# A change to a kernel

A Trainium2 kernel in raw Bass. Each change is traced through the code before it is run; then its result is given, and at the end why.

## The inputs

From the reference program:

~~~python
D_MODEL = 1024
BATCH = 1
SEQ = 1024
DEPTH = 1
DEC_BATCH = 8
DEC_SEQ = 1
PAST_LEN = 2048
PAGE_SIZE = 128
HEAD_DIM = 64
ATTN_WIDTH = D_MODEL // 2
N_HEADS = ATTN_WIDTH // HEAD_DIM
N_KV_HEADS = 2
Q_PER_KV = N_HEADS // N_KV_HEADS
KV_WIDTH = N_KV_HEADS * HEAD_DIM
WINDOW = 128
ROPE_THETA = 10000.0
LRU_WIDTH = D_MODEL - ATTN_WIDTH
LRU_HEADS = 8
LRU_BLOCK = LRU_WIDTH // LRU_HEADS
CONV_WIDTH = 4
LRU_C = 8.0
IN_WIDTH = ATTN_WIDTH + 2 * KV_WIDTH + 2 * LRU_WIDTH
SPLITS = [ATTN_WIDTH, ATTN_WIDTH + KV_WIDTH, ATTN_WIDTH + 2 * KV_WIDTH, ATTN_WIDTH + 2 * KV_WIDTH + LRU_WIDTH]
N_GROUPS = 4
EXPERTS_PER_GROUP = 8
TOP_K = 2
D_EXPERT = D_MODEL // 4
EPS = 1e-6
NEG_INF = -1e30
kernel_name = "hymba_rglru_swa_sink_hmoe_step"
~~~

The reference program's inputs, by name, type and shape:

~~~text
x_prompt: float32 [1, 1024, 1024]
x_sample: float32 [8, 1, 1024]
cache_k_win: float32 [1, 8, 128, 2, 64]
cache_v_win: float32 [1, 8, 128, 2, 64]
state_conv: float32 [1, 8, 3, 512]
state_lru_h: float32 [1, 8, 512]
ln1_g: float32 [1, 1024]
w_in: float32 [1, 1024, 1792]
w_conv: float32 [1, 4, 512]
b_conv: float32 [1, 512]
w_rg_a: float32 [1, 8, 64, 64]
b_rg_a: float32 [1, 512]
w_rg_x: float32 [1, 8, 64, 64]
b_rg_x: float32 [1, 512]
lru_lambda: float32 [1, 512]
attn_sinks: float32 [1, 8]
gn_attn: float32 [1, 512]
gn_lru: float32 [1, 512]
w_out: float32 [1, 1024, 1024]
ln2_g: float32 [1, 1024]
w_router_grp: float32 [1, 1024, 4]
b_router_grp: float32 [1, 4]
w_router_exp: float32 [1, 1024, 32]
b_router_exp: float32 [1, 32]
w_exp_gate: float32 [1, 4, 8, 1024, 256]
w_exp_up: float32 [1, 4, 8, 1024, 256]
w_exp_down: float32 [1, 4, 8, 256, 1024]
final_g: float32 [1024]
~~~

## The kernel

This version passes the check below. Parts that the changes do not touch are left out, as marked.

~~~python
from contextlib import ExitStack
import numpy as np
import concourse.bass as bass
from concourse import mybir
F32 = mybir.dt.float32
BF16 = mybir.dt.bfloat16
I32 = mybir.dt.int32
U32 = mybir.dt.uint32
ALU = mybir.AluOpType
ACT = mybir.ActivationFunctionType
AX_X = mybir.AxisListType.X
ds = bass.ds
P = 128
D_MODEL = 1024
KD = D_MODEL // P
SEQ = 1024
NDEC = 8
TOKENS = SEQ + NDEC
NPT = SEQ // P
NT = NPT + 1
# ... lines 21 to 26 left out
ATTN = N_HEADS * HEAD_DIM
KV = N_KV * HEAD_DIM
# ... lines 29 to 38 left out
NE = N_GROUPS * N_PER_GROUP
NR = N_GROUPS + NE
D_EXPERT = D_MODEL // 4
KF = D_EXPERT // P
TOPK = 2
CAP = P
SLOTS = 96
STRIP = 32
PER_E = SLOTS // STRIP
PER_R = P // STRIP
# ... lines 49 to 54 stand in the diff
GUW = KD * 2 * D_EXPERT
F_G, F_D = (NE - NG) % NG, (NE - ND) % ND
DNW = KF * D_MODEL
# ... lines 58 to 61 left out
GELU_A = 0.044715
C_W, C_B, C_BA, C_BX, C_LAM, C_GN, C_ST, C_H0 = 0, 4, 5, 6, 7, 8, 9, 33
# ... lines 64 to 70 stand in the diff
    def up(self):
        self.n += 1
        return 1
    def now(self):
        return self.base + self.n
    def at(self, base):
        self.base, self.n = base, 0
def build(nc, a):
# ... lines 79 to 84 stand in the diff
            return ctx.enter_context(nc.sbuf_tensor(name, shape, dt))
        def sem(name):
            return ctx.enter_context(nc.semaphore(name))
        class Region:
            def __init__(self, t):
                self.t, self.words, self.at = t, t.shape[-1], 0
            def cut(self, *shape):
                n = int(np.prod(shape))
                v = self.t[:, self.at:self.at + n]
                self.at += n
                assert self.at <= self.words, (self.at, self.words)
                if len(shape) == 2:
                    v = v.rearrange("p (a b) -> p a b", a=shape[0])
                if len(shape) == 3:
                    v = v.rearrange("p (a b c) -> p a b c", a=shape[0], b=shape[1])
                return v
            def phase(self, at=0):
                self.at = at
        PS = ctx.enter_context(nc.psum_tensor("PS", [P, 8, 512], F32))
        cst = sb("cst", [P, K_N])
# ... lines 105 to 107 left out
        g1 = sb("g1", [P, KD])
        gna = sb("gna", [P, NFT])
        sinkb = sb("sinkb", [P, N_HEADS])
        sinkc = sb("sinkc", [N_HEADS, 1])
        chp = sb("chp", [P, NFT, C_N])
        drv = sb("drv", [P, NFT, 4])
# ... lines 114 to 120 stand in the diff
        comb = sb("comb", [P, NT, 2])
        xin = sb("xin", [P, 2, D_MODEL])
        rot = sb("rot", [P, 2, ATTN + KV])
        smo = sb("smo", [P, NFT, O_N])
        ident = cst[:, K_ID:K_ID + P]
        upper = cst[:, K_UP:K_UP + P]
# ... lines 127 to 132 left out
        RB = Region(big[:, n_e + n_c:])
# ... lines 134 to 145 left out
        wgu = [big[:, i * GUW:(i + 1) * GUW] for i in range(2)]
# ... lines 147 to 162 left out
        RD = Region(sb("RD", [P, 9240])[:, :])
# ... lines 164 to 214 left out
        lev = RD.cut(MAXV, NE)
        lex = RD.cut(MAXV, NE)
# ... lines 217 to 223 stand in the diff
        RD.phase()
        RB.phase()
        yp = RB.cut(4, TOPK * D_MODEL)
        RD.phase()
        ob = RD.cut(2, D_MODEL)
        RD.phase(RD.words - D_MODEL)
# ... lines 230 to 240 stand in the diff
        cst_in = sem("cst_in")
        par_in = sem("par_in")
# ... lines 243 to 266 left out
        en_ok = sem("en_ok")
        kT_ok = sem("kT_ok")
# ... lines 269 to 275 stand in the diff
        rbc_ps = sem("rbc_ps")
        rbc_ok = sem("rbc_ok")
# ... lines 278 to 310 left out
        kwin_out = sem("kwin_out")
# ... lines 312 to 316 left out
        var2_ok = sem("var2_ok")
        rs2_ok = sem("rs2_ok")
# ... lines 319 to 325 stand in the diff
        top_ok = sem("top_ok")
        eexp_ok = sem("eexp_ok")
        M_ok = sem("M_ok")
        rk_ps = sem("rk_ps")
        idx_ok = sem("idx_ok")
# ... lines 331 to 336 stand in the diff
        xgT_ps = sem("xgT_ps")
        xga_ok = sem("xga_ok")
        xgd_ok = sem("xgd_ok")
        gu_ps = sem("gu_ps")
# ... lines 341 to 348 left out
        pidg_ok = sem("pidg_ok")
# ... lines 350 to 354 left out
        ob_ok = sem("ob_ok")
        gm0 = sem("gm0")
# ... lines 357 to 363 stand in the diff
        wxy_in = [sem("wxy_in0"), sem("wxy_in1")]
        xt_out = [sem("xt_out0"), sem("xt_out1")]
        scat = [sem("scat0"), sem("scat1")]
        gu_in = [sem("gu_in%d" % i) for i in range(NG)]
        dn_in = [sem("dn_in%d" % i) for i in range(ND)]
        f_done = sem("f_done")
        xg_in = [sem("xg_in0"), sem("xg_in1"), sem("xg_in2")]
# ... lines 371 to 374 left out
        def unit(n):
            return n, n % 2, n % 3, n // 2, n // 3
        def further(v):
            return v + NU, 0, 0, v + NU // 2, v + NU // 3
        def expert(r, j):
            return (PER_R * r + j) // PER_E
# ... lines 381 to 389 left out
        def alone(eng):
            eng.sem_inc(passed, 1)
        @block.sync
        def _(sp):
            def load_x(t, p, rows, sems):
                sp.dma_start(xin[0:rows, p, :], a["x"][ds(t * P, rows), :]).then_inc(sems[p], 16)
            load_x(0, 0, P, x_in)
            sp.dma_start(cst[:, 0:K_MASK], a["cst"][:, 0:K_MASK]).then_inc(id_in, 16)
# ... lines 398 to 401 left out
            sp.dma_start(cst[:, K_MASK:], a["cst"][:, K_MASK:]).then_inc(cst_in, 16)
# ... lines 403 to 421 left out
            sp.dma_start(a["p_k"], rot[:, 1, ATTN:]).then_inc(kwin_out, 16)
            sp.dma_start(a["p_v"], v_all[:, NPT, :]).then_inc(kwin_out, 16)
            sp.dma_start(a["s_k"][:, WINDOW - 1, :], rot[0:NDEC, 0, ATTN:]).then_inc(kwin_out, 16)
            sp.dma_start(a["s_v"][:, WINDOW - 1, :], v_all[0:NDEC, NT, :]).then_inc(kwin_out, 16)
# ... lines 426 to 440 left out
            load_x(NPT, 0, NDEC, x_in2)
            load_x(TURN[1], 1, P, x_in2)
            sp.wait_ge(lru_ok, NFT + 1)
# ... lines 444 to 450 stand in the diff
            def load_dn(e):
                sp.dma_start(wdn[e % ND], a["wexp"][e, :, GUW:]).then_inc(dn_in[e % ND], 16)
            sp.wait_ge(sa_pv, NDEC)
            sp.wait_ge(vnew_out, 16)
            sp.wait_ge(kwin_out, 64)
# ... lines 456 to 458 left out
            for i in range(NT):
                t, p = TURN[i], i % 2
                rows = P if t < NPT else NDEC
# ... lines 462 to 465 left out
                sp.dma_start(xtab[t * P:t * P + rows, :], xn[0:rows, p, :]).then_inc(xt_out[p], 16)
            sp.wait_ge(op_ps, 2 * NT)
            load_dn(1)
# ... lines 469 to 475 stand in the diff
            for r in range(NU):
                for e in range(NE):
                    if e + NG < NE and last_round(e) == r:
                        sp.wait_ge(gu_ps, r + 1)
                        load_gu(e + NG)
# ... lines 481 to 486 left out
            sp.wait_ge(gu_ps, last_round(NE - NG) + 1)
# ... lines 488 to 491 left out
            with sp.If(nv > 0):
                with sp.Fori(0, nv) as v:
                    e = sp.value_load(vtab[0:1, ds(v, 1)], min_val=0, max_val=NE - 1)
                    sp.wait_ge(f_done, v + 1)
                    sp.dma_start(wgu[F_G], a["wexp"][ds(e, 1), :, 0:GUW].rearrange("o p n -> (o p) n")).then_inc(gu_in[F_G], 16)
                    sp.dma_start(wdn[F_D], a["wexp"][ds(e, 1), :, GUW:].rearrange("o p n -> (o p) n")).then_inc(dn_in[F_D], 16)
# ... lines 498 to 501 left out
            def load_y(t):
                rows = rows_of(t)
# ... lines 504 to 507 left out
            for t in range(NT):
# ... lines 509 to 512 left out
                rows = rows_of(t)
                sp.dma_start(a["y"][t * P:t * P + rows, :], ob[0:rows, t % 2, :]).then_inc(o_out[t % 2], 16)
            sp.wait_ge(o_out[0], 16 * 5)
            sp.wait_ge(o_out[1], 16 * 4)
            sp.wait_ge(kwin_out, 64)
# ... lines 518 to 521 left out
        def _(pool):
# ... lines 523 to 527 left out
            pool.memset(v_all[:, 0, :], 0.0).then_inc(mem0, 1)
            pool.memset(mT_all[:, 0:NFT, SEQ:], 0.0).then_inc(mem0, 1)
# ... lines 530 to 543 stand in the diff
                root(rsx[:, t:t + 1], varx[:, t:t + 1], x_rstd)
# ... lines 545 to 551 left out
            pool.wait_ge(attn_ok, NPT)
# ... lines 553 to 573 left out
            def scatter(i):
                t, p = TURN[i], i % 2
                rows = P if t < NPT else NDEC
# ... lines 577 to 608 stand in the diff
                    pool.wait_ge(yo_out[p2], 16 * r2)
                nc.gpsimd.tensor_copy(pids[:, p2, :], lists[:, ds(col, 1), 1]).then_inc(pids_ok, 1)
# ... lines 611 to 613 left out
                alone(pool)
                pool.indirect_dma_start(ypair, bass.IndirectOffsetOnAxis(pids[:, p2, :].bitcast(U32), 0),
# ... lines 616 to 644 stand in the diff
                root(rs3[:, ds(t, 1)], ss3[:, ds(t, 1)], rs3_ok)
        @block.scalar
        def _(act):
            A = nc.scalar.activation
# ... lines 649 to 656 left out
            def softmax(b):
                act.wait_ge(nmax_ok, b + 1)
                A(es, dsink, ACT.Exp).then_inc(es_ok, 1)
                for h in range(N_HEADS):
                    e = E[:, h // 2, (h % 2) * 256:(h % 2 + 1) * 256]
                    A(e, e, ACT.Exp, bias=nm[:, h:h + 1], accum_out=rs[:, h:h + 1]).then_inc(exp_ok, 1)
            def evict_qkv(t):
# ... lines 664 to 667 left out
                if t < NPT:
                    A(u_sb[:, 0:ATTN], PS[:, 4, :], ACT.Copy, scale=rsx[:, t:t + 1])
                    A(u_sb[:, ATTN:], PS[:, 5, 0:KV], ACT.Copy, scale=rsx[:, t:t + 1]).then_inc(u_ok, 1)
                    A(v_all[:, t + 1, :], PS[:, 5, KV:2 * KV], ACT.Copy, scale=rsx[:, t:t + 1]).then_inc(v_ok, 1)
# ... lines 672 to 675 left out
                A(u_sb[0:NDEC, 3 * DQ:], PS[96:96 + NDEC, 4, 0:ATTN + KV - 3 * DQ], ACT.Copy, scale=r8).then_inc(u_ok, 1)
                A(v_all[0:NDEC, t + 1, :], PS[96:96 + NDEC, 4, ATTN + KV - 3 * DQ:DQ], ACT.Copy, scale=r8).then_inc(v_ok, 1)
            act.wait_ge(g1_in, 16)
            act.wait_ge(mem0, 7)
            def square_x(t):
# ... lines 681 to 683 left out
                A(junk[:, :], xin[:, t % 2, :], ACT.Square, accum_out=ssx[:, t:t + 1]).then_inc(x_sq, 1)
            def evict_q(t):
                act.wait_ge(qkT_ps, 2 * t + 1)
                A(qT.rearrange("q a c -> q (a c)"), PS[:, 7, :], ACT.Copy, scale=HEAD_DIM ** -0.5).then_inc(qT_ok, 1)
# ... lines 688 to 695 left out
            for t in range(1, NT):
# ... lines 697 to 703 left out
                for q in (0, 2, 3):
                    act.wait_ge(pt_ps, 2 * b + 1 + q // 2)
                    A(PT[:, q, :], PS[:, q, :], ACT.Copy).then_inc(pta_ok, 1)
# ... lines 707 to 710 left out
                A(sqa[:, b % 2].rearrange("q a c -> q (a c)"), PS[:, 6, :], ACT.Square).then_inc(sqa_ok, 1)
            act.wait_ge(par_in, 16 * 9)
            act.wait_ge(sa_s, 1 + 8 + 1)
            A(saS[0:8, :], saS[0:8, :], ACT.Exp)
            A(sa_es[0:8, :], sa_mx[0:8, :], ACT.Exp, bias=sinkc[:, :], scale=-1.0).then_inc(sa_e, 1)
            act.wait_ge(expl_ok, 1)
            A(drv[:, :, 0], drv[:, :, 0], ACT.Exp, scale=-1.0).then_inc(drv_ok, 1)
            act.wait_ge(sa_m, 2)
# ... lines 719 to 725 stand in the diff
                act.wait_ge(pool_done, 2 * f + 1)
                A(inn, yb, ACT.Square).then_inc(y2_ok, 1)
                for c in range(3):
# ... lines 729 to 732 left out
                    A(trs[:, cols], PS[:, 6, 0:CHUNK], ACT.Tanh, bias=dv[:, 0:1], scale=0.5).then_inc(gate_ok, 1)
                    act.wait_ge(gt_ps, 6 * f + 2 * c + 2)
                    A(tib[:, cols], PS[:, 7, 0:CHUNK], ACT.Tanh, bias=dv[:, 1:2], scale=0.5).then_inc(gate_ok, 1)
                act.wait_ge(gate_ok, 6 * f + 6 + 1)
                A(wv, trs, ACT.Exp, bias=dv[:, 3:4], scale=dv[:, 3:4]).then_inc(a_ok, 1)
                act.wait_ge(a_ok, f + 1)
                A(trs, trs, ACT.Tanh, bias=dv[:, 2:3], scale=dv[:, 2:3]).then_inc(s_ok, 1)
                act.wait_ge(inn_ok, f + 1)
                A(inn, inn, ACT.Tanh, scale=GELU_C).then_inc(th_ok, 1)
                act.wait_ge(s_ok, f + 2)
                A(sqh, trs, ACT.Sqrt, scale=0.25).then_inc(sqrt_ok, 1)
                act.wait_ge(out_ok, f + 1)
                A(sqb, yb, ACT.Square).then_inc(sqb_ok, 1)
# ... lines 746 to 757 left out
            for i in range(NT):
                t = TURN[i]
                rows = P if t < NPT else NDEC
                act.wait_ge(x2_ok, 2 * i + 2)
                act.wait_ge(ss2_ok, i + 1)
                A(junk[0:rows, :], x2_all[0:rows, t, :], ACT.Square, accum_out=ss2[0:rows, t:t + 1]).then_inc(ss2_ok, 1)
                if i >= 1:
                    act.wait_ge(r_ps, i)
                for half in range(2):
# ... lines 767 to 772 left out
                    A(xT2[:, 4 * half:4 * half + 4, 0:rows], src.rearrange("q (a c) -> q a c", a=4), ACT.Copy).then_inc(xT2a_ok, 1)
                act.wait_ge(lgx_ok, i + 1)
# ... lines 775 to 788 stand in the diff
                    act.wait_ge(yo_out[p2], 16 * r2)
                act.wait_ge(y_ps, 2 * n + 1)
                A(yo[:, p2, 0:512], PS[:, 5, :], ACT.Copy).then_inc(yoa_ok, 1)
            def unit_hT(u):
                n, p2, p3, r2, r3 = u
# ... lines 794 to 807 stand in the diff
            act.wait_ge(vtab_ok, 1)
            nv = act.value_load(vtab[0:1, 2 * MAXV:2 * MAXV + 1], min_val=0, max_val=MAXV)
            with act.If(nv > 0):
                with act.Fori(0, nv) as v:
                    unit_x(further(v))
# ... lines 813 to 816 left out
            with act.Fori(0, NT) as t:
                act.wait_ge(x3_ok, t + 1)
                act.wait_ge(ss3_ok, t + 1)
                A(junk[:, :], x2_all[:, ds(t, 1), :].rearrange("q o c -> q (o c)"), ACT.Square,
                  accum_out=ss3[:, ds(t, 1)]).then_inc(ss3_ok, 1)
        @block.vector
        def _(dve):
# ... lines 824 to 832 left out
            def variance(t):
                dve.wait_ge(x_sq, t + 1)
                V.tensor_scalar(varx[:, t:t + 1], ssx[:, t:t + 1], 1.0 / D_MODEL, EPS, ALU.mult, ALU.add).then_inc(x_var, 1)
# ... lines 836 to 894 left out
            dve.wait_ge(o_ps, NPT)
# ... lines 896 to 910 left out
            dve.wait_ge(asq_ok, NPT)
# ... lines 912 to 939 left out
            dve.wait_ge(drv_ok, 1)
# ... lines 941 to 980 left out
            with dve.Fori(0, NFT) as f:
# ... lines 982 to 986 left out
                V.tensor_copy(dv, drv[:, ds(f, 1), :].rearrange("q o c -> q (o c)")).then_inc(cp_ok, 1)
# ... lines 988 to 1057 left out
            for n in range(2):
                cols = slice(512 * n, 512 * n + 512)
                V.tensor_tensor(x2_all[0:NDEC, NPT, cols], decA[:, cols], decL[:, cols], ALU.add).then_inc(x2_ok, 1)
# ... lines 1061 to 1072 left out
            def variance2(i):
                t = TURN[i]
                dve.wait_ge(ss2_ok, i + 2)
                V.tensor_scalar(var2[:, t:t + 1], ss2[:, t:t + 1], 1.0 / D_MODEL, EPS, ALU.mult, ALU.add).then_inc(var2_ok, 1)
            def norm2(i):
                t, p = TURN[i], i % 2
                rows = P if t < NPT else NDEC
# ... lines 1080 to 1087 left out
            def choose(i):
# ... lines 1089 to 1105 left out
                V.tensor_scalar(ohg, cst[:, K_IE:K_IE + 4], sc[:, 4:5], None, ALU.is_equal).then_inc(dve_done, dq.up())
# ... lines 1107 to 1121 left out
                V.tensor_scalar(sc[:, 4:5], sc[:, 4:5], float(N_PER_GROUP), None, ALU.mult).then_inc(dve_done, dq.up())
# ... lines 1123 to 1125 left out
                V.tensor_scalar(rr[:, 3, :], rr[:, 0, :], float(CAP * MAXC - SLOTS), float(P * NU - SLOTS), ALU.mult, ALU.add).then_inc(dve_done, dq.up())
                for k in range(TOPK):
                    V.tensor_scalar(oh[:, k, :], cst[:, K_IE:K_IE + NE], rr[:, 0, k:k + 1], None, ALU.is_equal).then_inc(dve_done, dq.up())
# ... lines 1129 to 1131 left out
                V.tensor_scalar(M, M, cst[:, K_VALID + t:K_VALID + t + 1], None, ALU.mult).then_inc(M_ok, 1)
# ... lines 1133 to 1140 left out
                V.tensor_copy(comb[:, t, 0:1], sc[:, 7:8]).then_inc(dve_done, dq.up())
                V.tensor_tensor(comb[:, t, 1:2], sc[:, 7:8], sc[:, 3:4], ALU.mult).then_inc(dve_done, dq.up())
            def place(i, between=None):
# ... lines 1144 to 1150 left out
                V.tensor_tensor(jnk32, oh, rk.rearrange("q (o c) -> q o c", o=1).to_broadcast([P, TOPK, NE]), ALU.mult).then_inc(dve_done, dq.up())
# ... lines 1152 to 1154 left out
                V.scalar_tensor_tensor(rr[:, 2, :], rr[:, 1, :], float(SLOTS), rr[:, 3, :], ALU.is_ge, ALU.mult).then_inc(dve_done, dq.up())
                V.scalar_tensor_tensor(rr[:, 1, :], rr[:, 0, :], float(SLOTS), rr[:, 1, :], ALU.mult, ALU.add).then_inc(dve_done, dq.up())
                dve.wait_ge(dve_done, dq.now())
                V.tensor_tensor(vpos[:, 0, :], rr[:, 1, :], rr[:, 2, :], ALU.add).then_inc(dve_done, dq.up())
# ... lines 1159 to 1167 stand in the diff
            variance2(0)
            norm2(0)
# ... lines 1170 to 1201 left out
            V.tensor_tensor(lev, incl.rearrange("q (o c) -> q o c", o=1).to_broadcast([P, MAXV, NE]),
                                    bc(cst[:, K_IV:K_IV + MAXV], NE), ALU.is_le).then_inc(dve_done, dq.up())
# ... lines 1204 to 1209 left out
            V.tensor_tensor(ev[:, 1, :], cst[:, K_IV:K_IV + MAXV], ev[:, 1, :], ALU.subtract).then_inc(dve_done, dq.up())
            dve.wait_ge(dve_done, dq.now())
            V.scalar_tensor_tensor(ev[:, 1, :], ev[:, 0, :], float(MAXC), ev[:, 1, :], ALU.mult, ALU.add).then_inc(dve_done, dq.up())
            dve.wait_ge(dve_done, dq.now())
            V.tensor_scalar(ev[:, 1, :], ev[:, 1, :], float(NU), float(NCOL - 1), ALU.add, ALU.min).then_inc(dve_done, dq.up())
            V.tensor_scalar(ev[:, 0, :], ev[:, 0, :], float(NE - 1), None, ALU.min).then_inc(dve_done, dq.up())
# ... lines 1216 to 1222 left out
            V.memset(jnk32, 0.0).then_inc(cnt_ok, 1)
            def unit_h(u):
                n, p2, p3, r2, r3 = u
                dve.wait_ge(th2_ok, n + 1)
                V.scalar_tensor_tensor(hh[:, p2, :], hh[:, p2, :], 1.0, PS[:, 2 + p2, 0:D_EXPERT], ALU.add, ALU.mult)\
                    .then_inc(hg_ok, 1)
                dve.wait_ge(hg_ok, n + 1)
                V.scalar_tensor_tensor(hh[:, p2, :], hh[:, p2, :], 0.5, PS[:, 2 + p2, D_EXPERT:2 * D_EXPERT], ALU.mult,
# ... lines 1231 to 1251 stand in the diff
            with dve.If(nv > 0):
                with dve.Fori(0, nv) as v:
                    unit_x(further(v))
                    unit_h(further(v))
                    unit_y(further(v))
                dve.wait_ge(vtab_ok, 1)
# ... lines 1258 to 1265 stand in the diff
                if t >= 2:
                    dve.wait_ge(o_out[t % 2], 16 * (t // 2))
                V.scalar_tensor_tensor(ob[:, t % 2, :], x2_all[:, t, :], rs3[:, t:t + 1], gfb, ALU.mult, ALU.mult)\
                    .then_inc(ob_ok, 1)
            def mean(t):
                dve.wait_ge(ss3_ok, t + 2)
                V.tensor_scalar(ss3[:, t:t + 1], ss3[:, t:t + 1], 1.0 / D_MODEL, EPS, ALU.mult, ALU.add).then_inc(var3_ok, 1)
# ... lines 1273 to 1282 left out
        def _(pe):
            MM, TR = nc.tensor.matmul, nc.tensor.transpose
# ... lines 1285 to 1323 left out
            def turn_e(b):
                for lo in range(2):
                    for k in range(4):
                        h = 4 * lo + k
                        pe.wait_ge(en_ok, 8 * b + h + 1)
                        for kk in range(2):
                            at = (h % 2) * 256 + kk * P
# ... lines 1331 to 1345 left out
            def turn_qk(t):
# ... lines 1347 to 1353 left out
                TR(PS[:, 0, 0:P], rot[:, t % 2, ATTN:], ident).then_inc(qkT_ps, 1)
# ... lines 1355 to 1379 left out
            MM(PS[:, 2, 0:P], ones[:, :], dg[:, 1024:1024 + P], start=True, stop=True).then_inc(rbc_ps, 1)
            pe.wait_ge(rbc_ok, 1)
            pe.wait_ge(attn_ok, NPT)
            pe.wait_ge(sqa_ok, NPT)
# ... lines 1384 to 1452 left out
            def turn_x2(i, half):
# ... lines 1454 to 1459 left out
                for k in range(4 * half, 4 * half + 4):
                    at = slice((k % 4) * P, (k % 4 + 1) * P)
                    if t == NPT:
                        o = MM(PS[:, 7, 8 * k:8 * k + 8], x2_all[0:NDEC, t, k * P:(k + 1) * P], ident[0:8, 0:8],
                               start=True, stop=True)
                    else:
                        o = TR(PS[:, t_bank(i, half), at], x2_all[:, t, k * P:(k + 1) * P], ident)
                o.then_inc(xT2_ps, 1)
# ... lines 1468 to 1474 stand in the diff
                for k in range(KD):
                    if k % 4 == 0:
                        pe.wait_ge(xT2a_ok, 2 * i + k // 4 + 1)
                    o = MM(PS[0:rows, 4, 0:NR], xT2[:, k, 0:rows], wr[:, k, :], start=(k == 0), stop=(k == KD - 1))
                o.then_inc(r_ps, 1)
            def ranks(i):
# ... lines 1481 to 1484 left out
                MM(PS[:, 5, NE:2 * NE], ones[:, :], M, start=True, stop=True).then_inc(rk_ps, 1)
# ... lines 1486 to 1493 left out
            pe.wait_ge(asq_ok, NPT)
# ... lines 1495 to 1504 left out
            for t in range(NT):
                rows = P if t < NPT else NDEC
                at = slice(t * P, t * P + rows)
# ... lines 1508 to 1546 left out
            router(NT - 1)
            ranks(NT - 1)
# ... lines 1549 to 1573 stand in the diff
                n, p2, p3, r2, r3 = u
                for e in range(expert(n, 0), expert(n, PER_R - 1) + 1):
                    pe.wait_ge(dn_in[e % ND], 16 * (e // ND) + 16)
                pe.wait_ge(hTa_ok, n + 1)
                for half in range(2):
                    pe.wait_ge(yod_ok if half else yoa_ok, n + 1)
                    for k in range(KF):
                        at = k * D_MODEL + half * 512
                        for j in range(PER_R):
                            own = slice(STRIP * j, STRIP * j + STRIP)
                            o = MM(PS[own, 5 + half, :], hT[:, p2, k, own], wdn[expert(n, j) % ND][:, at:at + 512],
                                   start=(k == 0), stop=(k == KF - 1))
                    o.then_inc(y_ps, 1)
            def unit_gu(u):
                n, p2, p3, r2, r3 = u
# ... lines 1589 to 1598 stand in the diff
                n, p2, p3, r2, r3 = u
                pe.wait_ge(h_ok, n + 1)
                for k in range(KF):
                    o = TR(PS[:, 4, k * P:(k + 1) * P], hh[:, p2, k * P:(k + 1) * P], ident)
                o.then_inc(hT_ps, 1)
            def unit_y(u):
                n, p2, p3, r2, r3 = u
                pe.wait_ge(dn_in[F_D], 16 * (n - NU) + 16 * (len(range(F_D, NE, ND)) + 1))
                pe.wait_ge(hTa_ok, n + 1)
                for half in range(2):
                    pe.wait_ge(yod_ok if half else yoa_ok, n + 1)
                    for k in range(KF):
                        at = k * D_MODEL + half * 512
# ... lines 1612 to 1625 stand in the diff
            pe.wait_ge(vtab_ok, 1)
            nv = pe.value_load(vtab[0:1, 2 * MAXV:2 * MAXV + 1], min_val=0, max_val=MAXV)
            with pe.If(nv > 0):
                with pe.Fori(0, nv) as v:
                    unit_x(further(v))
# ... lines 1631 to 1633 left out
                    pe.wait_ge(y_ps, 2 * v + 2 * NU + 2)
                    pe.sem_inc(f_done, 1)
                pe.wait_ge(vtab_ok, 1)
def constants():
# ... lines 1638 to 1646 left out
    for t in range(NT):
        pos = t * P + np.arange(P) if t < NPT else np.full(P, PAST_LEN)
        ang = pos.astype(np.float32)[:, None] * inv.astype(np.float32)[None, :]
        c[:, K_CS + 64 * t:K_CS + 64 * t + 32] = np.cos(ang)
        c[:, K_CS + 64 * t + 32:K_CS + 64 * t + 64] = np.sin(ang)
    c[:, K_THR:K_THR + 8] = SLOTS + CAP * np.arange(8)
    c[:, K_IE:K_IE + NE] = np.arange(NE)
# ... lines 1654 to 1661 stand in the diff
    pair = [0, 4, 1, 5, 2, 6, 3, 7]
    cst, pay = constants()
    w_in = n["w_in"][0]
    q = w_in[:, :ATTN].reshape(D_MODEL, N_HEADS, HEAD_DIM)[:, pair].reshape(D_MODEL, ATTN)
    wqkv = np.concatenate([q, w_in[:, ATTN:QKV]], 1)
# ... lines 1667 to 1675 left out
    def chan(v):
        return v.reshape(NFT, P, -1).transpose(1, 0, 2)
    chp = np.concatenate([
        chan(n["w_conv"][0].T), chan(n["b_conv"][0]), chan(n["b_rg_a"][0]), chan(n["b_rg_x"][0]), chan(n["lru_lambda"][0]),
        chan(n["gn_lru"][0]), chan(n["state_conv"][0].transpose(2, 1, 0).reshape(LRU, 24)), chan(n["state_lru_h"][0].T)], 2)
# ... lines 1681 to 1687 stand in the diff
    out = {
        "x": np.concatenate([n["x_prompt"][0], n["x_sample"][:, 0]], 0),
        "cst": cst, "payload": pay, "g1": n["ln1_g"][0].reshape(KD, P).T, "g2c": n["ln2_g"][0].reshape(KD, P).T, "gna": gna,
        "sinkc": n["attn_sinks"][0][pair][:, None], "sinks": n["attn_sinks"][0], "chp": chp,
        "wr": tiles(np.concatenate([n["w_router_grp"][0], n["w_router_exp"][0]], 1)),
# ... lines 1693 to 1701 left out
def kernel(**inputs):
# ... lines 1703 to 1711 left out
    def rows(lo, hi):
# ... lines 1713 to 1720 left out
~~~

## The check

Each version is built for the chip and then run in the instruction-level simulator with its race detector on. The run must end, and the outputs must be finite and agree with the reference within bounds. A version can fail by a data race, a semaphore race, a deadlock, NaN or inf, wrong values, a read of memory that it has not written, or a refusal by the build. The simulator fills memory that was never written with NaN and refuses most reads of bytes that still belong to an earlier tile.

## Change 1, to the kernel above

~~~diff
--- before.py
+++ after.py
@@ -49,6 +49,9 @@
 NU = NE * SLOTS // P
 MAXC = -(-(TOKENS - SLOTS) // CAP)
 NCOL = NU + NE * MAXC
+NQ = P // STRIP
+CHUNK_D = D_MODEL // NQ
+NSTRIP = PER_R * NU
 MAXV = TOPK * TOKENS // (SLOTS + 1) + 1
 NG = 4
 ND = 5
@@ -64,7 +67,8 @@
 C_N = 41
 O_XS, O_HS, O_XL, O_HL, O_N = 0, 8, 16, 19, 20
 K_ID, K_UP, K_MASK, K_CS, K_THR, K_IE, K_IV, K_VALID = 0, 128, 256, 1280, 1856, 1864, 1896, 1920
-K_N = 1920 + NT
+K_Q = 1920 + NT
+K_N = K_Q + 1
 class Count:
     def __init__(self):
         self.base, self.n = 0, 0
@@ -79,6 +83,7 @@
     xtab = nc.dram_tensor("xtab", (TOKENS, D_MODEL), F32).ap()
     ypair = nc.dram_tensor("ypair", (TOPK * TOKENS, D_MODEL), F32).ap()
     rowlist = nc.dram_tensor("rowlist", (CAP * NCOL, 2), I32).ap()
+    toklist = nc.dram_tensor("toklist", (STRIP * PER_R * NCOL, 1), I32).ap()
     vnew = nc.dram_tensor("vnew", (NDEC, KV), F32).ap()
     with ExitStack() as ctx:
         def sb(name, shape, dt=F32):
@@ -114,7 +119,7 @@
         wr = sb("wr", [P, KD, NR])
         brb = sb("brb", [P, NR])
         g2c = sb("g2c", [P, KD])
-        payload = sb("payload", [P, NT, 4], I32)
+        payload = sb("payload", [P, NT, 5], I32)
         stat = sb("stat", [P, 12, NT])
         ssx, varx, rsx, val, ral, vll, rll, ss2, var2, rs2 = (stat[:, i, :] for i in range(10))
         ss3, rs3 = stat[:, 10, :], stat[:, 11, :]
@@ -217,7 +222,8 @@
         ev = RD.cut(2, MAXV)
         RD.phase()
         xg = RD.cut(3, D_MODEL)
-        xgT = RD.cut(2, KD, P)
+        xgT = RD.cut(2, D_MODEL)
+        xgU = xgT.rearrange("p b (k c) -> p b k c", k=KD)
         hh = RD.cut(2, D_EXPERT)
         hT = RD.cut(2, KF, P)
         yo = RD.cut(2, D_MODEL)
@@ -230,11 +236,14 @@
         gfb = RD.cut(D_MODEL)
         blank = gfb[:, D_MODEL - 2 * NCOL:].bitcast(I32).rearrange("p (n c) -> p n c", c=2)
         lists = rot[:, 0, 0:2 * NCOL].bitcast(I32).rearrange("p (n c) -> p n c", c=2)
+        tl = rot[:, 1, 0:NSTRIP].bitcast(I32)
+        pid = rot[:, 1, NSTRIP:2 * NSTRIP].bitcast(I32)
         junk = sb("junk", [P, D_MODEL], BF16)
         idxg = sb("idxg", [P, 8], U32)
         idxp = sb("idxp", [P, 8], U32)
         idxs = sb("idxs", [P, 2, 2], U32)
-        vpos = sb("vpos", [P, 3, 2], I32)
+        idxt = sb("idxt", [P, 2, 2], U32)
+        vpos = sb("vpos", [P, 5, 2], I32)
         pidg = sb("pidg", [P, 3, 1], I32)
         pids = sb("pids", [P, 2, 1], I32)
         vtab = sb("vtab", [1, 2 * MAXV + 2], I32)
@@ -269,7 +278,6 @@
         attn_ok = sem("attn_ok")
         sqa_ok = sem("sqa_ok")
         asq_ok = sem("asq_ok")
-        asum_ok = sem("asum_ok")
         drv_ok = sem("drv_ok")
         expl_ok = sem("expl_ok")
         diag_ok = sem("diag_ok")
@@ -319,7 +327,6 @@
         xn_ok = sem("xn_ok")
         xT2_ps = sem("xT2_ps")
         xT2a_ok = sem("xT2a_ok")
-        wr_ok = sem("wr_ok")
         r_ps = sem("r_ps")
         lgx_ok = sem("lgx_ok")
         ege_ok = sem("ege_ok")
@@ -331,6 +338,8 @@
         dec_ok = sem("dec_ok")
         lists_init = sem("lists_init")
         lists_in = sem("lists_in")
+        tscat = [sem("tscat0"), sem("tscat1")]
+        tl_in = sem("tl_in")
         cnt_ok = sem("cnt_ok")
         vtab_ok = sem("vtab_ok")
         passed = sem("passed")
@@ -357,7 +366,6 @@
         dve_done = sem("dve_done")
         pool_done = sem("pool_done")
         g_free = sem("g_free")
-        x3a = sem("x3a")
         gf_in = sem("gf_in")
         x_in = [sem("x_in0"), sem("x_in1")]
         x_in2 = [sem("x_in2_0"), sem("x_in2_1")]
@@ -444,7 +452,7 @@
             sp.dma_start(a["rec"], smo[:, :, :]).then_inc(smo_out, 16)
             sp.wait_ge(ss_ps, 2)
             sp.dma_start(g2b, a["g2"].partition_broadcast(P)).then_inc(pre_in, 16)
-            sp.wait_ge(lists_init, 16)
+            sp.wait_ge(lists_init, 32)
             sp.dma_start(gfb, a["gf"].partition_broadcast(P)).then_inc(gf_in, 16)
             def load_gu(e):
                 sp.dma_start(wgu[e % NG], a["wexp"][e, :, 0:GUW]).then_inc(gu_in[e % NG], 16)
@@ -469,7 +477,7 @@
             load_gu(2)
             load_dn(2)
             load_gu(3)
-            sp.wait_ge(xg_in[0], 16)
+            sp.wait_ge(xg_in[0], 16 * PER_R)
             load_dn(3)
             load_dn(4)
             gone = 0
@@ -530,14 +538,15 @@
             pool.memset(blank, NOROW).then_inc(gm0, 1)
             pool.wait_ge(gm0, 1)
             pool.dma_start(rowlist.rearrange("(p n) c -> p n c", p=CAP), blank).then_inc(lists_init, 16)
+            pool.dma_start(toklist.rearrange("(p n c) o -> p n (c o)", p=P, c=2), blank[:, 0:NCOL // 2, :]).then_inc(lists_init, 16)
             def root(out, var, signal):
                 nc.gpsimd.tensor_tensor(out, var, mhalf[:, 0:1], ALU.pow).then_inc(signal, 1)
             pool.wait_ge(mem0, 7)
             def sum_squares(b):
                 pool.wait_ge(sqa_ok, b + 1)
                 h = sqa[:, b % 2]
-                nc.gpsimd.tensor_tensor(h[:, 0:2, :], h[:, 0:2, :], h[:, 2:4, :], ALU.add).then_inc(asum_ok, 1)
-                pool.wait_ge(asum_ok, b + 1)
+                nc.gpsimd.tensor_tensor(h[:, 0:2, :], h[:, 0:2, :], h[:, 2:4, :], ALU.add).then_inc(gm0, 1)
+                pool.wait_ge(gm0, b + 2)
                 nc.gpsimd.tensor_tensor(asq[:, b * P:(b + 1) * P], h[:, 0, :], h[:, 1, :], ALU.add).then_inc(asq_ok, 1)
             def rstd(t):
                 pool.wait_ge(x_var, t + 1)
@@ -577,32 +586,40 @@
                 pool.wait_ge(idx_ok, i + 1)
                 alone(pool)
                 for k in range(TOPK):
+                    pool.indirect_dma_start(toklist, bass.IndirectOffsetOnAxis(idxt[0:rows, p, k:k + 1], 0),
+                                            payload[0:rows, t, 4:5], None).then_inc(tscat[p], 16)
+                for k in range(TOPK):
                     pool.indirect_dma_start(rowlist, bass.IndirectOffsetOnAxis(idxs[0:rows, p, k:k + 1], 0),
                                             payload[0:rows, t, 2 * k:2 * k + 2], None).then_inc(scat[p], 16)
-            pool.wait_ge(lists_init, 16)
+            pool.wait_ge(lists_init, 32)
             root2(0)
             for i in range(1, NT):
                 root2(i)
                 scatter(i - 1)
             scatter(NT - 1)
-            pool.wait_ge(scat[0], 32 * 5)
-            pool.wait_ge(scat[1], 32 * 4)
-            pool.wait_ge(kwin_out, 64)
-            pool.dma_start(lists, rowlist.rearrange("(p n) c -> p n c", p=CAP)).then_inc(lists_in, 16)
             pool.wait_ge(r_ps, NT)
             for p in range(2):
                 pool.wait_ge(xt_out[p], 16 * (5 - p))
-            pool.wait_ge(lists_in, 16)
-            def gather(u, col):
-                n, p2, p3, r2, r3 = u
-                if not isinstance(n, int) or n >= 3:
-                    pool.wait_ge(xgT_ps, 2 * n - 4)
-                nc.gpsimd.tensor_copy(pidg[:, p3, :], lists[:, ds(col, 1), 0]).then_inc(pidg_ok, 1)
-                pool.wait_ge(pidg_ok, n + 1)
+            pool.wait_ge(tl_in, 16 * NQ)
+            nc.gpsimd.tensor_scalar(pid, tl, cst[:, K_Q:K_Q + 1], None, ALU.add).then_inc(gm0, 1)
+            pool.wait_ge(gm0, NPT + 2)
+            def gather(n):
+                p3 = n % 3
+                if n >= 3:
+                    pool.wait_ge(xgd_ok, n - 2)
                 alone(pool)
-                pool.indirect_dma_start(xg[:, p3, :], None, xtab,
-                                        bass.IndirectOffsetOnAxis(pidg[:, p3, :].bitcast(U32), 0),
-                                        bounds_check=TOKENS - 1, oob_is_err=False).then_inc(xg_in[p3], 16)
+                for j in range(PER_R):
+                    pool.indirect_dma_start(xg[:, p3, j * CHUNK_D:(j + 1) * CHUNK_D], None,
+                                            xtab.rearrange("t (q e) -> (t q) e", q=NQ),
+                                            bass.IndirectOffsetOnAxis(pid[:, PER_R * n + j:PER_R * n + j + 1].bitcast(U32), 0),
+                                            bounds_check=NQ * TOKENS - 1, oob_is_err=False).then_inc(xg_in[p3], 16)
+            def gather_rows(v, col):
+                nc.gpsimd.tensor_copy(pidg[:, 0, :], lists[:, ds(col, 1), 0]).then_inc(pidg_ok, 1)
+                pool.wait_ge(pidg_ok, v + 1)
+                alone(pool)
+                pool.indirect_dma_start(xg[:, 0, :], None, xtab,
+                                        bass.IndirectOffsetOnAxis(pidg[:, 0, :].bitcast(U32), 0),
+                                        bounds_check=TOKENS - 1, oob_is_err=False).then_inc(xg_in[0], 16)
             def spread(u, col):
                 n, p2, p3, r2, r3 = u
                 if not isinstance(n, int) or n >= 2:
@@ -616,29 +633,31 @@
                                         yo[:, p2, :], None,
                                         bounds_check=TOPK * TOKENS - 1, oob_is_err=False).then_inc(yo_out[p2], 16)
             for n in range(3):
-                gather(unit(n), n)
+                gather(n)
+            pool.wait_ge(lists_in, 16)
             for n in range(NU):
                 if n + 3 < NU:
-                    gather(unit(n + 3), n + 3)
+                    gather(n + 3)
                 if n + 3 == NU:
                     pool.wait_ge(vtab_ok, 1)
                     col = pool.value_load(vtab[0:1, MAXV:MAXV + 1], min_val=0, max_val=NCOL - 1)
-                    gather(further(0), col)
+                    pool.wait_ge(xgd_ok, NU - 2)
+                    gather_rows(0, col)
                 spread(unit(n), n)
             nv = pool.value_load(vtab[0:1, 2 * MAXV:2 * MAXV + 1], min_val=0, max_val=MAXV)
             with pool.If(nv > 0):
                 with pool.Fori(0, nv) as v:
                     col = pool.value_load(vtab[0:1, ds(v + MAXV + 1, 1)], min_val=0, max_val=NCOL - 1)
-                    pool.wait_ge(xgT_ps, 2 * v + 2 * NU + 2)
-                    gather(further(v + 1), col)
+                    pool.wait_ge(xgT_ps, 2 * v + 2)
+                    gather_rows(v + 1, col)
                     col = pool.value_load(vtab[0:1, ds(v + MAXV, 1)], min_val=0, max_val=NCOL - 1)
                     spread(further(v), col)
                     pool.wait_ge(yo_out[0], 16 * v + 16 * (NU // 2 + 1))
-                    pool.wait_ge(xg_in[0], 16 * v + 16 * (NU // 3 + 2))
+                    pool.wait_ge(xg_in[0], 16 * v + 16 * (PER_R * (NU // 3) + 2))
                 pool.wait_ge(vtab_ok, 1)
             for p in range(2):
                 pool.wait_ge(yo_out[p], 16 * (NU // 2))
-            pool.wait_ge(xg_in[0], 16 * (NU // 3 + 1))
+            pool.wait_ge(xg_in[0], 16 * (PER_R * (NU // 3) + 1))
             pool.memset(junk[:, 0:2], 0.0).then_inc(g_free, 1)
             with pool.Fori(0, NT) as t:
                 pool.wait_ge(var3_ok, t + 1)
@@ -719,7 +738,7 @@
             A(saP[:, 0:NFT * NDEC], saT.rearrange("q a b -> q (a b)"), ACT.Square).then_inc(sa_sq, 1)
             for k in range(KD):
                 o = A(wr[:, k, :], wr[:, k, :], ACT.Copy, scale=g2c[:, k:k + 1])
-            o.then_inc(wr_ok, 1)
+            o.then_inc(drv_ok, 1)
             act.wait_ge(rbc_ok, 1)
             with act.Fori(0, NFT) as f:
                 act.wait_ge(y_ok, 3 * f + 4)
@@ -775,14 +794,23 @@
                 A(eg, lg[:, 0:4], ACT.Exp, bias=sc[:, 0:1], accum_out=sc[:, 1:2]).then_inc(ege_ok, 1)
                 act.wait_ge(top_ok, i + 1)
                 A(sc[:, 3:4], toe[:, 1:2], ACT.Exp, bias=sc[:, 2:3]).then_inc(eexp_ok, 1)
+            act.wait_ge(kwin_out, 64)
+            act.wait_ge(tscat[0], 32 * 5)
+            act.wait_ge(tscat[1], 32 * 4)
+            for q in range(NQ):
+                act.dma_start(tl[STRIP * q:STRIP * q + STRIP, :], toklist.rearrange("(i m) o -> i (m o)", i=STRIP)[:, 0:NSTRIP])\
+                    .then_inc(tl_in, 16)
+            act.wait_ge(scat[0], 32 * 5)
+            act.wait_ge(scat[1], 32 * 4)
+            act.dma_start(lists, rowlist.rearrange("(p n) c -> p n c", p=CAP)).then_inc(lists_in, 16)
             def unit_th(u):
                 n, p2, p3, r2, r3 = u
                 act.wait_ge(gu_ps, n + 1)
                 A(hh[:, p2, :], PS[:, 2 + p2, 0:D_EXPERT], ACT.Tanh, scale=0.5).then_inc(th2_ok, 1)
             def unit_x(u):
                 n, p2, p3, r2, r3 = u
-                act.wait_ge(xgT_ps, 2 * n + 1)
-                A(xgT[:, p2, 0:4, :], PS[:, 0, :].rearrange("q (a c) -> q a c", a=4), ACT.Copy).then_inc(xga_ok, 1)
+                act.wait_ge(xgT_ps, 2 * (n - NU) + 1)
+                A(xgU[:, p2, 0:4, :], PS[:, 0, :].rearrange("q (a c) -> q a c", a=4), ACT.Copy).then_inc(xga_ok, 1)
             def unit_y(u):
                 n, p2, p3, r2, r3 = u
                 if not isinstance(n, int) or n >= 2:
@@ -794,14 +822,10 @@
                 act.wait_ge(hT_ps, n + 1)
                 A(hT[:, p2, :, :], PS[:, 4, 0:2 * P].rearrange("q (a c) -> q a c", a=2), ACT.Copy).then_inc(hTa_ok, 1)
             act.wait_ge(cnt_ok, 1)
-            unit_x(unit(0))
             unit_th(unit(0))
-            unit_x(unit(1))
             unit_hT(unit(0))
             for n in range(NU - 1):
                 unit_th(unit(n + 1))
-                if n + 2 < NU:
-                    unit_x(unit(n + 2))
                 unit_y(unit(n))
                 unit_hT(unit(n + 1))
             unit_y(unit(NU - 1))
@@ -1159,9 +1183,13 @@
                 dve.wait_ge(dve_done, dq.now())
                 V.tensor_scalar(vpos[:, 1, :], vpos[:, 0, :], 7, None, ALU.logical_shift_right).then_inc(dve_done, dq.up())
                 V.tensor_scalar(vpos[:, 2, :], vpos[:, 0, :], P - 1, None, ALU.bitwise_and).then_inc(dve_done, dq.up())
+                V.tensor_scalar(vpos[:, 3, :], vpos[:, 0, :], 5, None, ALU.logical_shift_right).then_inc(dve_done, dq.up())
+                V.tensor_scalar(vpos[:, 4, :], vpos[:, 0, :], STRIP - 1, None, ALU.bitwise_and).then_inc(dve_done, dq.up())
                 dve.wait_ge(dve_done, dq.now())
                 if i >= 2:
                     dve.wait_ge(scat[p], 32 * (i // 2))
+                    dve.wait_ge(tscat[p], 32 * (i // 2))
+                V.scalar_tensor_tensor(idxt[:, p, :], vpos[:, 4, :], float(PER_R * NCOL), vpos[:, 3, :], ALU.mult, ALU.add)
                 V.scalar_tensor_tensor(idxs[:, p, :], vpos[:, 2, :], float(NCOL), vpos[:, 1, :], ALU.mult, ALU.add)\
                     .then_inc(idx_ok, 1)
             x2_half(1, 0)
@@ -1231,21 +1259,27 @@
                                        ALU.mult).then_inc(h_ok, 1)
             def unit_x(u):
                 n, p2, p3, r2, r3 = u
-                dve.wait_ge(xgT_ps, 2 * n + 2)
-                V.tensor_copy(xgT[:, p2, 4:8, :], PS[:, 1, :].rearrange("q (a c) -> q a c", a=4)).then_inc(xgd_ok, 1)
+                dve.wait_ge(xgT_ps, 2 * (n - NU) + 2)
+                V.tensor_copy(xgU[:, p2, 4:8, :], PS[:, 1, :].rearrange("q (a c) -> q a c", a=4)).then_inc(xgd_ok, 1)
             def unit_y(u):
                 n, p2, p3, r2, r3 = u
                 if not isinstance(n, int) or n >= 2:
                     dve.wait_ge(yo_out[p2], 16 * r2)
                 dve.wait_ge(y_ps, 2 * n + 2)
                 V.tensor_copy(yo[:, p2, 512:1024], PS[:, 6, :]).then_inc(yod_ok, 1)
-            unit_x(unit(0))
+            def turn(n):
+                dve.wait_ge(xg_in[n % 3], 16 * PER_R * (n // 3 + 1))
+                if n >= 2:
+                    dve.wait_ge(gu_ps, n - 1)
+                V.transpose(xgT[:, n % 2, :], xg[:, n % 3, :].rearrange("p (j c k) -> p j k c", j=PER_R, k=KD)).then_inc(xgd_ok, 1)
+            dve.wait_ge(cnt_ok, 1)
+            turn(0)
+            turn(1)
             unit_h(unit(0))
-            unit_x(unit(1))
             for n in range(NU - 1):
+                if n + 2 < NU:
+                    turn(n + 2)
                 unit_h(unit(n + 1))
-                if n + 2 < NU:
-                    unit_x(unit(n + 2))
                 unit_y(unit(n))
             unit_y(unit(NU - 1))
             nv = dve.value_load(vtab[0:1, 2 * MAXV:2 * MAXV + 1], min_val=0, max_val=MAXV)
@@ -1258,8 +1292,8 @@
             def add_y(t):
                 dve.wait_ge(yp_in[t % 4], 16 * (t // 4 + 1))
                 x2 = x2_all[:, t, :]
-                V.scalar_tensor_tensor(x2, yp[:, t % 4, 0:D_MODEL], comb[:, t, 0:1], x2, ALU.mult, ALU.add).then_inc(x3a, 1)
-                dve.wait_ge(x3a, t + 1)
+                V.scalar_tensor_tensor(x2, yp[:, t % 4, 0:D_MODEL], comb[:, t, 0:1], x2, ALU.mult, ALU.add).then_inc(dve_done, dq.up())
+                dve.wait_ge(dve_done, dq.now())
                 V.scalar_tensor_tensor(x2, yp[:, t % 4, D_MODEL:], comb[:, t, 1:2], x2, ALU.mult, ALU.add).then_inc(x3_ok, 1)
             def finish(t):
                 dve.wait_ge(rs3_ok, t + 1)
@@ -1468,7 +1502,7 @@
             def router(i):
                 rows = P if TURN[i] < NPT else NDEC
                 if i == 0:
-                    pe.wait_ge(wr_ok, 1)
+                    pe.wait_ge(drv_ok, 2)
                     pe.wait_ge(dec_ok, 1)
                 else:
                     pe.wait_ge(M_ok, i)
@@ -1549,25 +1583,23 @@
             pe.wait_ge(cnt_ok, 1)
             def unit_x(u):
                 n, p2, p3, r2, r3 = u
-                pe.wait_ge(xg_in[p3], 16 * r3 + 16)
-                if not isinstance(n, int) or n > 0:
-                    pe.wait_ge(xga_ok, n)
-                    pe.wait_ge(xgd_ok, n)
+                pe.wait_ge(xg_in[0], 16 * (n - NU) + 16 * (PER_R * (NU // 3) + 1))
+                pe.wait_ge(xgd_ok, n)
+                xp = xg[:, 0, :].rearrange("p (c k) -> p k c", k=KD)
                 for k in range(KD):
-                    o = TR(PS[:, k // 4, (k % 4) * P:(k % 4 + 1) * P], xg[:, p3, k * P:(k + 1) * P], ident)
+                    o = TR(PS[:, k // 4, (k % 4) * P:(k % 4 + 1) * P], xp[:, k], ident)
                     if k % 4 == 3:
                         o.then_inc(xgT_ps, 1)
             def round_gu(u):
                 n, p2, p3, r2, r3 = u
                 for e in range(expert(n, 0), expert(n, PER_R - 1) + 1):
                     pe.wait_ge(gu_in[e % NG], 16 * (e // NG) + 16)
-                pe.wait_ge(xga_ok, n + 1)
+                pe.wait_ge(xgd_ok, n + 1)
                 for k in range(KD):
-                    if k == 4:
-                        pe.wait_ge(xgd_ok, n + 1)
                     for j in range(PER_R):
                         own = slice(STRIP * j, STRIP * j + STRIP)
-                        o = MM(PS[own, 2 + p2, :], xgT[:, p2, k, own], wgu[expert(n, j) % NG][:, k * 512:(k + 1) * 512],
+                        at = j * CHUNK_D + k * STRIP
+                        o = MM(PS[own, 2 + p2, :], xgT[:, p2, at:at + STRIP], wgu[expert(n, j) % NG][:, k * 512:(k + 1) * 512],
                                start=(k == 0), stop=(k == KD - 1))
                 o.then_inc(gu_ps, 1)
             def round_y(u):
@@ -1589,10 +1621,10 @@
                 pe.wait_ge(gu_in[F_G], 16 * (n - NU) + 16 * (len(range(F_G, NE, NG)) + 1))
                 for k in range(KD):
                     if k == 0:
-                        pe.wait_ge(xga_ok, n + 1)
+                        pe.wait_ge(xga_ok, n - NU + 1)
                     if k == 4:
                         pe.wait_ge(xgd_ok, n + 1)
-                    o = MM(PS[:, 2 + p2, :], xgT[:, p2, k, :], wgu[F_G][:, k * 512:(k + 1) * 512],
+                    o = MM(PS[:, 2 + p2, :], xgU[:, p2, k, :], wgu[F_G][:, k * 512:(k + 1) * 512],
                            start=(k == 0), stop=(k == KD - 1))
                 o.then_inc(gu_ps, 1)
             def unit_hT(u):
@@ -1612,14 +1644,10 @@
                         o = MM(PS[:, 5 + half, :], hT[:, p2, k, :], wdn[F_D][:, at:at + 512],
                                start=(k == 0), stop=(k == KF - 1))
                     o.then_inc(y_ps, 1)
-            unit_x(unit(0))
             round_gu(unit(0))
-            unit_x(unit(1))
             unit_hT(unit(0))
             for n in range(NU - 1):
                 round_gu(unit(n + 1))
-                if n + 2 < NU:
-                    unit_x(unit(n + 2))
                 round_y(unit(n))
                 unit_hT(unit(n + 1))
             round_y(unit(NU - 1))
@@ -1654,8 +1682,9 @@
     c[:, K_IV:K_IV + MAXV] = np.arange(MAXV)
     c[:, K_VALID:K_VALID + NT] = 1.0
     c[NDEC:, K_VALID + NPT] = 0.0
+    c[:, K_Q] = np.arange(P) // STRIP
     tok = (np.arange(NT)[None, :] * P + np.arange(P)[:, None]).astype(np.int32)
-    pay = np.stack([tok, 2 * tok, tok, 2 * tok + 1], -1).astype(np.int32)
+    pay = np.stack([tok, 2 * tok, tok, 2 * tok + 1, NQ * tok], -1).astype(np.int32)
     return c, pay
 def layout(inputs):
     n = {k: np.asarray(v) for k, v in inputs.items()}
@@ -1681,7 +1710,8 @@
     gna = n["gn_attn"][0].reshape(N_HEADS, HEAD_DIM)[pair].reshape(NFT, P).T
     wo = n["w_out"][0]
     woa = wo[:ATTN].reshape(N_HEADS, HEAD_DIM, D_MODEL)[pair].reshape(ATTN, D_MODEL)
-    wgu = np.concatenate([n["w_exp_gate"][0], n["w_exp_up"][0]], -1).reshape(NE, KD, P, 2 * D_EXPERT)
+    wgu = np.concatenate([n["w_exp_gate"][0], n["w_exp_up"][0]], -1)
+    wgu = wgu.reshape(NE, P, KD, 2 * D_EXPERT).transpose(0, 2, 1, 3)
     wd = n["w_exp_down"][0].reshape(NE, KF, P, D_MODEL)
     wexp = np.concatenate([wgu.transpose(0, 2, 1, 3).reshape(NE, P, -1), wd.transpose(0, 2, 1, 3).reshape(NE, P, -1)], 2)
     ck, cv = n["cache_k_win"][0], n["cache_v_win"][0]
~~~

### Trace

1. Hunks in order.
- Constants NQ, CHUNK_D, NSTRIP; K_Q adds a cst column.
- DRAM toklist; payload gains a fifth word.
- xgT becomes two flat 1024-word buffers, with view xgU.
- tl and pid are cut from rot[:,1]; idxt is added; vpos has five rows.
- asum_ok, wr_ok and x3a go; their uses move to gm0, drv_ok and dve_done. tscat and tl_in arrive.
- lists_init waits become 32; the SP wait on xg_in[0] becomes 64.
- Pool: second init DMA, toklist scatters, pid, four quarter-row gathers per round, gather_rows for the further rounds.
- ACT: loads tl and lists; no evictions in fixed rounds.
- DVE: idxt, and turn(n) by V.transpose.
- PE: no transposes of xg in fixed rounds; new slices of xgT; rebased counts.
- Host: K_Q, payload, feature order of wgu.

2. Sizes. NE=32 and SLOTS=96 give NU=24. MAXC=ceil(936/128)=8, NCOL=24+256=280. NQ=4, CHUNK_D=256, NSTRIP=96. toklist has 32*4*280=35840 entries. Its init view is p=128, n=140, c=2, and blank[:,0:140,:] has the same shape. tl uses words 0..95 and pid 96..191 of a 640-word row, so neither reaches lists in rot[:,0].

3. Do the toklist indices match its load? Position v goes to (v&31)*1120+(v>>5). The load view "(i m) o" with i=32 has m=1120, so row i, column s holds position 32s+i. Strips 0..95 are positions 0..3071, exactly the 24 fixed rounds. Products stay below 35840, exact in fp32. Overflow positions land in strips from 96 on and are not loaded.

4. Does the layout give the right product? Partition 32q+i gets pid=4*tok+q, row 4*tok+q of the "(t q) e" view: features 256q..256q+255 of that token. The input of the transpose is "p (j c k) -> p j k c", with c of 32. Each 32x32 block swaps i and c, so partition 32q+c, column 256j+32k+i holds feature 256q+8c+k, which is 8*(32q+c)+k. The host reshape (NE,P,KD,..) places feature 8p+k at partition p, slice k. `at = j * CHUNK_D + k * STRIP` picks that block. The product agrees. The further path takes "p (c k) -> p k c", slice k, feature 8c+k, on the same weights.

5. Is the transpose legal? Both operands lie in SBUF and start at partition 0; the input has three free dimensions and 1024 elements, the output 1024 flat. The Trainium skill's VectorE page states 32x32 blocks, going to SBUF. It does not say whether the builder accepts a 4-D input beside a 2-D output, nor an fp32 one; this remains a small risk of refusal.

6. Empty slots. blank holds NOROW, whose value is left out. With pid=NOROW+q, it must exceed 4127 to be skipped by `bounds_check=NQ * TOKENS - 1`. The line is not printed. Skipped rows keep old bytes of xg at the same words as before; a bad but finite value within a transpose block would remain in that token's column, whose output row spread drops.

7. Index buffer idxt. It is written with no increment, followed by the idxs write carrying idx_ok. DVE is strict FIFO, and the skill's VectorE page has the next op wait until the pipe empties, so the later completion covers both. Reuse at i=2 waits tscat[0]>=32, the two DMAs of i=0; at i=8, 128, four groups. The group being waited for cannot be topped up by the next, which needs idx_ok. The vpos rows 3 and 4 are followed by the dve_done wait before use.

8. Merged semaphores. gm0 is 1 after the memset; sum_squares b waits b+2, so 2 for b=0 and 9 for b=7; pid makes 10 and the wait is NPT+2=10. drv_ok: ACT's exp gives 1, the wr copies later on the same queue give 2; DVE waits 1, PE 2. A DVE wait of 1 can be met only by the first, since ACT completes in order. add_y increments dve_done through dq and waits dq.now(); the printed unit functions do not touch it. Omitted lines using the removed names cannot be checked.

9. DMA ordering. Both init DMAs must give 32 before pool scatters or SP overwrites blank through gfb. ACT waits kwin_out 64, tscat[0] 160 and tscat[1] 128: two DMAs for five and four tiles. Then tl loads count 64 in tl_in, pool's wait. rot[:,0], where lists goes, is still being read by the s_k store? kwin_out 64 closes that. lists load follows scat 160 and 128, and pool waits lists_in before the first spread or gather_rows. ACT's waits come after its router loop, so they do not block scatter.

10. Fixed rounds. gather(0..2) issue freely. turn(0) waits xg_in[0]>=64, all four DMAs; turn(3) waits 128; turn(21) waits 512. gather(3) waits xgd_ok 1, set by turn(0); gather(23) waits 21, set by turn(20), the last user of slot 2. turn(2) waits gu_ps 1, round_gu(0) having read xgT[0]; turn(23) waits 22. round_gu(n) waits xgd_ok n+1.

11. Is there a cycle? DVE at n runs turn(n+2), unit_h(n+1), unit_y(n). turn(n+2) needs gather(n+2), issued in pool's trip n-1 after spread(n-2), which needs unit_y(n-2), earlier on DVE. gu_ps n+1 precedes round_gu(n+2) on PE. It makes progress. Bank 2+p2: PE's unit_hT(n) waits h_ok before round_gu(n+2), so DVE has finished with the bank.

12. Further rounds. gather_rows(0) comes at n=21 after xgd_ok 22, when turn(21) has left slot 0. It adds 16 to 512; PE waits 16*33=528. It cannot meet DVE's 512 early. PE waits xgd_ok 24, after turn(23). xgT_ps, xga_ok start at zero: waits are 1, 2 and 1; xgd_ok goes to 25. For v, pool waits xgT_ps 2v+2, then rewrites pidg and xg slot 0; pidg_ok waits are v+1, then v+2. The loop end waits 16v+544, the count after gather v+1. The tail waits 528 before g_free, the count when there is no further round; with that and the loop end's wait, ob cannot be overwritten by the spare gather.

13. PSUM at the first round: PE formerly followed ACT's unit_x. Now cnt_ok and xgd_ok come from DVE; ACT's printed PSUM reads in the router are the xT2 copies, which PE waits for by xT2a_ok. The ACT reads left after those are of SBUF lg and toe.

14. Space and host. Payload adds 36 bytes, cst 4, idxt and vpos 16 each; small. Semaphores: three removed, three added. The pool add takes int32 with an fp32 [P,1] scalar, at most 4127 for real rows, exact. The cst and payload host arrays grow together with their tiles.

15. Weighing. No fault is established. The riskiest new access is DVE reading xg and rewriting xgT; `dve.wait_ge(xg_in[n % 3], 16 * PER_R * (n // 3 + 1))` and, from turn(2) on, `dve.wait_ge(gu_ps, n - 1)` close it, together with `dve.wait_ge(cnt_ok, 1)` ahead of turn(0) and turn(1). Residual doubts are the operand shapes of the transpose and NOROW. The forecast is a pass.

Verdict before the run: it passes the check (chance of passing: 83 in 100).

### Result

The version passed the check. It also gave the right result on a Trainium2 chip.

## Why change 1 passed

A near version failed with a semaphore race:

~~~text
SemaphoreRace: SP (I-175) waits for semaphore $245 xg_in0 >= 16, which can be met by Pool (I-633) (incremented it to 16) and also by Pool (I-642) (incremented it to 64): on hardware the wait may pass after either.
~~~

From that version to this one (the hunks that bear on the fault; 8 others are left out):

~~~diff
--- before.py
+++ after.py
@@ -479,5 +478,5 @@
             load_dn(2)
             load_gu(3)
-            sp.wait_ge(xg_in[0], 16)
+            sp.wait_ge(xg_in[0], 16 * PER_R)
             load_dn(3)
             load_dn(4)
~~~

The place most easily broken is SP's wait before `load_dn(3)`. `gather(0)` now issues PER_R = 128/32 = 4 indirect DMAs, each `.then_inc(xg_in[p3], 16)`, so `xg_in[0]` passes 16, 32, 48 and 64.

The near version kept `sp.wait_ge(xg_in[0], 16)`. Its message names that wait and two increments that can meet it: Pool I-633, which brought it to 16, and Pool I-642, which brought it to 64. These are likely the first and last DMA of `gather(0)`.

The kept line, `sp.wait_ge(xg_in[0], 16 * PER_R)`, asks for 64, the whole group. The next group on this semaphore, `gather(3)`, waits `xgd_ok` 1. That comes from `turn(0)`, which has itself waited for 64, so no later increment can help reach 64.

The rule comes from the message: a wait must not be meetable by an increment that it does not count and that is ordered neither after the wait nor after the increments that it counts. The DMA page of the Trainium skill gives the ground: DMAs in flight on one semaphore can fill its count together, and the full count alone means that all has landed.

The earlier kernel had one 16-increment per gather, with `gather(3)` held behind `xgT_ps` 2, so 16 was the whole count there. The chip run also gave the right result for this version; the near version on a chip is not run.

The trace in hindsight. Step 10 decided most of it: turns wait for 64, 128 and 512, and `gather(3)` waits for `turn(0)`. The SP wait appears only in step 1 ("SP wait on xg_in[0] becomes 64") and is never tested against the four increments, though step 10's facts close it. Step 1 is too broad in saying that ACT has no evictions in fixed rounds: only those of xgT go, while ACT's `unit_y` and `unit_hT` still copy out of PSUM there. Step 7 takes from the VectorE page that the next op waits until the pipe empties, but the page calls this a start-to-start gap and not a data-visibility fence, and says that an op that is not held starts earlier. The recounts of 35840, 4127, 10, 528 and 16v+544 hold.

Step 5 rested on an unknown of the builder; the build and the chip run settle that the transpose is accepted and right. Step 6 rested on the unprinted NOROW; the runs show that its value served these inputs. Step 13 leans on lines left out for where `lg` and `toe` live, and step 8 for uses of the removed names.

To carry over. When one DMA per buffer is split into several on the same semaphore, recount every wait on it, those on other engines included, to the full group, and check that the next group cannot start before that count has been seen.
